# A change to a kernel

A Trainium2 kernel in Tile. Each change is traced through the code before it is run; then its result is given, and at the end why.

## The inputs

From the reference program:

~~~python
D_MODEL = 1024
BATCH = 1
SEQ = 256
DEPTH = 2
HEAD_DIM = 64
SB_HEADS = 8
MOBA_HEADS = 8
SB_WIDTH = SB_HEADS * HEAD_DIM
MOBA_WIDTH = MOBA_HEADS * HEAD_DIM
SB_Q_BLOCK = 128
MOBA_BLOCK = 256
MOBA_TOPK = 3
MOBA_Q_CHUNK = 128
ROPE_THETA = 500000.0
ROPE_DIM = HEAD_DIM // 4
D_FF = -(-8 * D_MODEL // (3 * 256)) * 256
DEEPNORM_ALPHA = (2 * DEPTH) ** 0.25
DEEPNORM_BETA = (8 * DEPTH) ** -0.25
LN_EPS = 1e-5
IN_COLS = 3 * SB_WIDTH + 3 * MOBA_WIDTH + 2 * D_MODEL
kernel_name = "hybrid_stickbreaking_moba_swiglu_deepnorm"
_drawn_inputs = setup_inputs
def setup_inputs(seed: int = 0) -> dict:
    key = jax.random.key(seed)
    ks = jax.random.split(key, 12)
    nrm = lambda k, shape, s: jax.random.normal(k, shape, jnp.float32) * s
    L = DEPTH
    return {
        "x": jax.random.normal(ks[0], (BATCH, SEQ, D_MODEL), jnp.float32),
        "w_in": nrm(ks[1], (L, D_MODEL, IN_COLS), D_MODEL ** -0.5),
        "w_branch_sb": nrm(ks[2], (L, SB_WIDTH, D_MODEL), SB_WIDTH ** -0.5),
        "w_branch_moba": nrm(ks[3], (L, MOBA_WIDTH, D_MODEL), MOBA_WIDTH ** -0.5),
        "w_out": nrm(ks[4], (L, D_MODEL, D_MODEL), D_MODEL ** -0.5 * DEEPNORM_BETA),
        "ln_mix_g": 1.0 + nrm(ks[5], (L, D_MODEL), 0.02),
        "ln_mix_b": nrm(ks[6], (L, D_MODEL), 0.02),
        "w_ffn_gate": nrm(ks[7], (L, D_MODEL, D_FF), D_MODEL ** -0.5),
        "w_ffn_up": nrm(ks[8], (L, D_MODEL, D_FF), D_MODEL ** -0.5),
        "w_ffn_down": nrm(ks[9], (L, D_FF, D_MODEL), D_FF ** -0.5 * DEEPNORM_BETA),
        "ln_ffn_g": 1.0 + nrm(ks[10], (L, D_MODEL), 0.02),
        "ln_ffn_b": nrm(ks[11], (L, D_MODEL), 0.02),
    }
def setup_inputs(seed=0):
    import zlib
    import numpy as np
    out = dict(_drawn_inputs(seed))
    spreads = {}
    factors = {}
    for name, (base, spread) in spreads.items():
        noise = np.random.default_rng([zlib.crc32(name.encode()), seed]).standard_normal(out[name].shape)
        drawn = base * np.exp(spread * noise) if base else spread * noise
        out[name] = __import__('jax').numpy.asarray(drawn.astype(out[name].dtype))
    for name, factor in factors.items():
        out[name] = (out[name] * factor).astype(out[name].dtype)
    return out
~~~

## The kernel

This version passes the check below. Parts that the changes do not touch are left out, as marked.

~~~python
from contextlib import ExitStack
import concourse.bass as bass
import concourse.tile as tile
from concourse import mybir
from concourse._compat import with_exitstack
F32 = mybir.dt.float32
F32R = mybir.dt.float32r
AF = mybir.ActivationFunctionType
OP = mybir.AluOpType
AX = mybir.AxisListType
PSUM = bass.MemoryType.PSUM
P = 128
DEPTH = 2
D = 1024
S = 256
KC = D // P
DH = 64
WIDTH = 512
NPAIR = 4
D_FF = 2816
NFC = D_FF // P
ROPE = 16
THETA = 500000.0
ALPHA = (2 * DEPTH) ** 0.25
EPS = 1e-5
NEG = -1e30
GCOLS = 1024
NG_LAYER = 122
DOWN = ((0, (4, 5), (6, 7), 1, (8, 9), 2, (10, 11), 3, (12, 13), 14, 15, 16, 17, 18, 19, 20, 21),
        (0, (4, 5), (6, 7), 1, (8, 9), 2, (10, 11), 3, (12, 13), 16, (14, 15), 17, 18, 19, 20, 21))
STEPS = [[e for d in down for e in
          ([("n", d)] if isinstance(d, int) else [("b", d[1]), ("a", d[0]), ("t", d[0]), ("u", d[0])])]
         for down in DOWN]
BASE = [sum(NG_LAYER - NFC + len(x) for x in STEPS[:l]) for l in range(DEPTH + 1)]
EARLY = [*range(8), 8, 14, 9, 15, 20, 24, 21, 25, *range(10, 14), *range(16, 20), 22, 23, *range(26, 40)]
NACT = 12
NWIDE = 2
NTOK_FC = 4
class Weave:
    def __init__(self):
        self.t = self.act_t = self.dve_t = self.pool_t = 0.0
        self.sides = []
        self.busy = False
    def act(self, e, n, f, *args, **kw):
        f(*args, **kw)
        self.act_t = max(self.act_t, e) + n / 1200.0 + ACT_FIXED
        return self.act_t + HOP
    def dve(self, e, n, f, *args, **kw):
        f(*args, **kw)
        self.dve_t = max(self.dve_t, e) + n / 960.0 + DVE_FIXED
        return self.dve_t + HOP
    def pool(self, e, f, *args, **kw):
        f(*args, **kw)
        self.pool_t = max(self.pool_t, e) + 0.3
        return self.pool_t + HOP
    def add(self, gen, due=0.0, last=False):
        side = [gen, due]
        self.sides.insert(len(self.sides) if last or not self.sides else len(self.sides) - 1, side)
        return side
    def _step(self, side):
        self.busy = True
        try:
            side[1] = next(side[0])
        except StopIteration:
            self.sides.remove(side)
        self.busy = False
    def tick(self):
        if self.busy:
            return
        for side in list(self.sides):
            while side in self.sides and side[1] <= self.t:
                self._step(side)
    def start(self, gen):
        side = self.add(gen)
        if not self.busy:
            self._step(side)
        return side
    def finish(self, sides):
        left = [s for s in sides if s in self.sides]
        while left:
            side = min(left, key=lambda s: s[1])
            self._step(side)
            left = [s for s in left if s in self.sides]
class WeightStream:
    def __init__(self, nc, pool, w, total, weave, rings):
        self.nc, self.pool, self.w, self.total, self.weave = nc, pool, w, total, weave
        self.loaded, self.split = 0, NWHOLE
        self.done = -1
        self.current = 0
        self.rings = rings
        self._lay()
        self.dma_t = 1.7
        self.raw, self.parts, self.there, self.ready, self.dma = {}, {}, {}, {}, {}
    def _lay(self):
        self.place, self.after, there, c = [], [], [], 0
# ... lines 96 to 108 left out
    def _pieces(self, g):
        if kind(g) == "a":
            return [slice(0, 512)]
        n = 2 if g < 4 else 1
        c = GCOLS // n
        return [slice(i * c, (i + 1) * c) for i in range(n)]
    def load(self, upto, between=lambda g, i: None):
        while self.loaded < self.total:
# ... lines 117 to 127 left out
            t = self.pool.tile([P, GCOLS], F32, tag="raw", name=f"raw{g}", bufs=NRAW)
# ... lines 129 to 135 left out
    def by_dma(self, g):
        l, r = where(g)
        return r < NG_LAYER - NFC and r in BY_DMA[l] or self.aside(g)
    def aside(self, g):
        l, r = where(g)
        r -= NG_LAYER - NFC
        return r >= 0 and STEPS[l][r][0] == "n" and STEPS[l][r][1] in ASIDE[l]
    def put_aside(self, l, places):
        for g, parts in zip(filter(self.aside, range(BASE[l], BASE[l + 1])), places):
            self.parts[g] = parts
            self.dma[g] = self.weave.add(self.dma_line(g), self.weave.t)
    def dma_line(self, g):
        nc, weave = self.nc, self.weave
        hi, lo = self.parts[g]
        nc.gpsimd.dma_start(hi, self.w[place(g)], max_dma_last_dim=4096)
        yield weave.t + DMA_HI
        if self.aside(g):
            e = weave.pool(weave.t, nc.gpsimd.tensor_scalar, lo, hi.bitcast(F32), -1.0, None, op0=OP.mult) + 2.7
        else:
            e = weave.act(weave.t, GCOLS, nc.scalar.mul, lo, hi.bitcast(F32), -1.0)
        yield e
        nc.gpsimd.dma_start(lo, self.w[place(g)], accum_op=OP.add, max_dma_last_dim=4096)
        self.ready[g] = weave.t + DMA_LO
    def line(self):
        nc, weave = self.nc, self.weave
# ... lines 161 to 203 left out
    def piece(self, g, i, e):
        if i == 0:
            self.parts[g] = tuple(ring[:, self.place[g]:self.place[g] + GCOLS] for ring in self.rings)
        (hi, lo), t, sl = self.parts[g], self.raw[g], self._pieces(g)[i]
        n = sl.stop - sl.start
        e = self.weave.act(e, n, self.nc.scalar.copy, hi[:, sl], t[:, sl])
        self.ready[g] = self.weave.dve(e, n, self.nc.vector.tensor_sub, lo[:, sl], t[:, sl], hi[:, sl].bitcast(F32))
        if sl.stop == GCOLS:
            self.raw.pop(g)
            self.split += 1
            self.load(g + 1 + NRAW)
    def used(self, g):
        self.done = max(self.done, g)
    def take(self, g):
        self.current = max(self.current, g)
        while self.split <= g:
            self.weave._step(self.side)
        while g in self.dma and g not in self.ready:
            self.weave._step(self.dma[g])
        self.weave.t = max(self.weave.t, self.ready[g])
        return self.parts[g]
LINES = 64
RING = 10 * GCOLS + LINES
NRAW = 6
NWHOLE = 1
START = (("x00", 4.4), ("x10", 5.4), ("x01", 6.4), ("w10", 6.4), ("w11", 7.4), ("x11", 7.4), ("w20", 8.2), ("x02", 9.0),
         ("w21", 9.7), ("x12", 10.3), ("w30", 11.0), ("w31", 11.7))
BY_DMA = ((18, 23, 28, 33, 38), (18, 23, 28, 33, 38))
ASIDE = ((), ())
X_AFTER = {(2, 0): (0, 2), (2, 1): (1, 2)}
NSPLIT = 10
HOLD = (8, 5)
FINE = 4
N_WARM = 8
LEAD = 2
DMA_HI = 6.0
DMA_LO = 6.5
BACKLOG = 0.37
HOP = 0.21
ACT_FIXED = 0.08
DVE_FIXED = 0.06
MARGIN = 0.29
LATE = 1.8
def place(g):
    l, r = where(g)
    if r >= NG_LAYER - NFC:
        r = NG_LAYER - NFC + STEPS[l][r - (NG_LAYER - NFC)][1]
    return l * NG_LAYER + (EARLY[r] if r < len(EARLY) else r)
def where(g):
    l = sum(g >= b for b in BASE[1:-1])
    return l, g - BASE[l]
def kind(g):
    l, r = where(g)
    return "n" if r < NG_LAYER - NFC else STEPS[l][r - (NG_LAYER - NFC)][0]
def shift(r):
    if 8 <= r < 16 or 24 <= r < 48 or 64 <= r < 100:
        return 16
    return 0
@with_exitstack
def hybrid_trunk_kernel(ctx: ExitStack, tc: tile.TileContext, w, xT_in, x_in, ln_in,
                        ident_in, mask_in, rope_in, out):
    nc = tc.nc
    big = ctx.enter_context(tc.tile_pool(name="big", bufs=1))
    wpool = ctx.enter_context(tc.tile_pool(name="wpool", bufs=1))
    acts = ctx.enter_context(tc.tile_pool(name="acts", bufs=NACT))
    const = ctx.enter_context(tc.tile_pool(name="const", bufs=1))
    work = ctx.enter_context(tc.tile_pool(name="work", bufs=1))
    small = ctx.enter_context(tc.tile_pool(name="small", bufs=2))
    psM = ctx.enter_context(tc.tile_pool(name="psM", bufs=2, space=PSUM))
    psC = ctx.enter_context(tc.tile_pool(name="psC", bufs=2, space=PSUM))
    psB = ctx.enter_context(tc.tile_pool(name="psB", bufs=2, space=PSUM))
    ctx.enter_context(tc.manual_schedule())
    def unit(name, shape, dt=F32):
        return acts.tile(shape, dt, tag="u4", name=name)
    def pair_tiles(name, shape):
        return tuple(unit(f"{name}_{n}", shape, F32R) for n in ("hi", "lo"))
    def small_work(name, shape):
        return work.tile(shape, F32, tag="T", name=name, bufs=3)
    def wide_work(name, dt=F32):
        return work.tile([P, 2, 2, 384], dt, tag="A", name=name, bufs=NWIDE)
    def bankM(name, shape):
        return psM.tile(shape, F32, tag="M", name=name)
    def bankC(name, shape):
        held.append(weave.t)
        return psC.tile(shape, F32, tag="C", name=name)
    taken, held = [False], [0.0, 0.0]
    def turnC(n=1):
        while max(held[-2:][:n]) > weave.t:
            yield weave.t + 0.1
    def holdC(n=1):
        held[-n:] = [1e9] * n
        return range(len(held) - n, len(held))
    def freeC(own, e):
        for i in own:
            held[i] = e
    def banksB(name):
        return psB.tile([P, 2, 512], F32, tag="B", name=name)
    def turnB():
        while taken[0]:
            yield weave.t + 0.1
        taken[0] = True
    few = big.tile([P, 32], F32, name="few")
    zero, mhalf = few[:, 0:1], few[:, 1:2]
    xT_hi = big.tile([P, KC, S], F32R, name="xT_hi")
    xT_lo = big.tile([P, KC, S], F32R, name="xT_lo")
    xs = [big.tile([P, D], F32, name=f"x{t}") for t in range(2)]
    whi = big.tile([P, RING], F32R, name="whi")
    rope = big.tile([P, 2, 2, ROPE], F32, name="rope")
    wlo = big.tile([P, RING], F32R, name="wlo")
    weave = Weave()
    ws = WeightStream(nc, wpool, w, BASE[-1], weave, (whi, wlo))
    act, dve, pool = weave.act, weave.dve, weave.pool
    xT_raw = [unit(f"xT_raw{t}", [P, KC, P]) for t in range(2)]
    ident = const.tile([P, P], F32, name="ident")
    ends = const.tile([P, 384], F32, name="ends")
    mask = const.tile([P, 2, P], F32, name="mask")
    warm = small.tile([P, 1], F32, tag="nmu", name="warm")
    nc.gpsimd.memset(ends, 0.0)
    nc.gpsimd.memset(ends[:, P - 1::2 * P], 1.0)
    nc.vector.memset(zero, 0.0)
    nc.vector.memset(mhalf, -0.5)
    busy = bankC("busy", [P, P])
    for i in range(N_WARM):
        nc.tensor.matmul(busy, zero.to_broadcast([P, P]), zero.to_broadcast([P, P]), start=True, stop=True)
    def load_xT(t, ks, queue):
        queue.dma_start(xT_raw[t][:, ks, :], xT_in[:, t, ks, :])
    def split_xT(t, ks, e):
        n = (ks.stop - ks.start) * P
        hi = xT_hi[:, ks, t * P:(t + 1) * P]
        e = act(e, n, nc.scalar.copy, hi, xT_raw[t][:, ks, :])
        dve(e, n, nc.vector.tensor_sub, xT_lo[:, ks, t * P:(t + 1) * P], xT_raw[t][:, ks, :], hi.bitcast(F32))
    kcs = [slice(0, 2), slice(2, 4), slice(4, 8)]
    ws.side = weave.add(ws.line(), last=True)
    for t, k in ((0, 0), (1, 0), (0, 1), (1, 1)):
        load_xT(t, kcs[k], nc.scalar)
    nc.scalar.activation(warm, zero, AF.Sigmoid)
    def between(g, i):
        if (g, i) in X_AFTER:
            t, k = X_AFTER[g, i]
            load_xT(t, kcs[k], nc.sync)
    ws.load(4, between)
    for (kind, a, b), e in START:
        if kind == "x":
            split_xT(int(a), kcs[int(b)], e)
        else:
            ws.piece(int(a), int(b), e)
    weave.t = 4.5
    def late_loads():
        nc.sync.dma_start(ident, ident_in)
        nc.sync.dma_start(rope, rope_in)
        nc.sync.dma_start(mask, mask_in)
        yield 60.0
        for t in range(2):
            nc.sync.dma_start(xs[t], x_in[t * P:(t + 1) * P, :])
    weave.add(late_loads(), 12.0)
    def mm(o, a, b, start, stop):
        nc.tensor.matmul(o, a, b, start=start, stop=stop)
        n = 1
        for d in b.shape[1:]:
            n *= d
        weave.t += (max(n, 256) / 2400.0 + 0.002) * a.shape[0] / P
    def mm3(o, s_hi, s_lo, m_hi, m_lo, start, stop):
        mm(o, s_hi, m_hi, start, False)
        mm(o, s_hi, m_lo, False, False)
        mm(o, s_lo, m_hi, False, stop)
        weave.tick()
    def transpose(o, a):
        nc.tensor.transpose(o, a, ident)
        weave.t += 0.11
    def pe_after(e):
        weave.t = max(weave.t, e)
    def pe_done():
        return weave.t + HOP
    def split_line(hi, lo, src, n, e):
        e = act(e, n, nc.scalar.copy, hi, src)
        yield e
        return dve(e, n, nc.vector.tensor_sub, lo, src, hi.bitcast(F32))
    def split_to(hi, lo, src, n):
        return weave.start(split_line(hi, lo, src, n, pe_done()))
    def whole(o, g, t, first):
        raw = ws.raw[g].rearrange("p (k c) -> p k c", k=2)
        for k in range(2):
            nc.tensor.matmul(o, xT_raw[t][:, 2 * g + k, :], raw[:, k, :], start=first and k == 0, stop=False)
            weave.t += 4 * WIDTH / 2400.0
            weave.tick()
    def tok_major(o, g, t, first, last, k0):
        if g < NWHOLE:
            return whole(o, g, t, first)
        hi, lo = ws.take(g)
        hi = hi.rearrange("p (k c) -> p k c", k=2)
        lo = lo.rearrange("p (k c) -> p k c", k=2)
        for k in range(2):
            ts = slice(t * P, (t + 1) * P)
            mm3(o, xT_hi[:, k0 + k, ts], xT_lo[:, k0 + k, ts], hi[:, k, :], lo[:, k, :],
                first and k == 0, last and k == 1)
    def both_tokens(name, g0, put):
        acc = [banksB(f"{name}{t}")[:, 0, :] if g0 == 4 else bankM(f"{name}{t}", [P, WIDTH]) for t in range(2)]
        order = ((0, 0), (1, 0), (0, 1), (1, 1), (0, 2), (1, 2), (0, 3)) if g0 <= 4 else \
            ((0, 0), (0, 1), (0, 2), (1, 0), (1, 1), (0, 3), (1, 2))
        for t, k in order + ((1, 3),):
            tok_major(acc[t], g0 + k, t, k == 0, k == 3, 2 * k)
            if t == 1:
                ws.used(g0 + k)
            if k == 3:
                put(t, acc[t])
    def feat_major(o, g):
        hi, lo = ws.take(g)
        hi = hi.rearrange("p (k c) -> p k c", k=KC)
        lo = lo.rearrange("p (k c) -> p k c", k=KC)
        for k in range(KC):
            mm3(o, hi[:, k, :], lo[:, k, :], xT_hi[:, k, :], xT_lo[:, k, :], k == 0, k == KC - 1)
        ws.used(g)
    def token_out(o, g, t, s_hi, s_lo, first, last):
        hi, lo = ws.take(g)
        ts = slice(t * P, (t + 1) * P)
        for c0, ps in o:
            cs = slice(c0, c0 + ps.shape[-1])
            mm3(ps, s_hi[:, ts], s_lo[:, ts], hi[:, cs], lo[:, cs], first, last)
    ROWS = [slice(h * DH, (h + 1) * DH) for h in range(2)]
    def scaled_line(hi, lo, src, n, c, e):
        e = act(e, n, nc.scalar.activation, hi, src, AF.Copy, scale=c)
        yield e
        return dve(e, n, nc.vector.scalar_tensor_tensor, lo, src, c, hi.bitcast(F32), op0=OP.mult, op1=OP.subtract)
    def rope_line(name, ps, t, put):
        tmp = small_work(f"{name}_tok{t}", [P, 8, DH])
        e = act(pe_done(), WIDTH, nc.scalar.copy, tmp, ps.rearrange("p (h d) -> p h d", d=DH))
        yield e
        half = ROPE // 2
        a = small.tile([P, 8, ROPE], F32, tag="ra", name=f"{name}_ra{t}", bufs=1)
        b = small.tile([P, 8, ROPE], F32, tag="rb", name=f"{name}_rb{t}", bufs=1)
        cc = rope[:, t, 0, None, :].to_broadcast([P, 8, ROPE])
        s0 = rope[:, t, 1, None, :half].to_broadcast([P, 8, half])
        s1 = rope[:, t, 1, None, half:].to_broadcast([P, 8, half])
        mul = nc.vector.tensor_mul
        dve(e, P, mul, a, tmp[:, :, :ROPE], cc)
        dve(e, P // 2, mul, b[:, :, :half], tmp[:, :, half:ROPE], s0)
        dve(e, P // 2, mul, b[:, :, half:], tmp[:, :, :half], s1)
        e = dve(e, 2 * P, nc.vector.tensor_add, tmp[:, :, :ROPE], a, b)
        yield e + MARGIN + (LATE if name == "l0qmb" else 0.0)
        yield from turnC()
        tp = bankC(f"{name}_tp{t}", [P, NPAIR, P])
        own = holdC()
        flat = tmp.rearrange("p h d -> p (h d)")
        pe_after(e)
        for p in range(NPAIR):
            transpose(tp[:, p, :], flat[:, p * P:(p + 1) * P])
        yield pe_done()
        e = yield from put(tp, slice(t * P, (t + 1) * P), pe_done())
        freeC(own, e)
    PARTS = ((0, P), (P, 384))
    def scores(name, q, k, m, p0):
        ss = [banksB(f"{name}_s{j}") for j in range(2)]
        for j, s in enumerate(ss):
            for qs, ks in ((slice(0, P), slice(0, P)), (slice(P, S), slice(0, S))):
                for n, (a, b) in enumerate(((0, 0), (0, 1), (1, 0))):
                    for h, r in enumerate(ROWS):
                        mm(s[:, h, qs.start:qs.start + ks.stop], q[a][r, p0 + j, qs], k[b][r, p0 + j, ks],
                           n == 0, n == 2)
        e = pe_done()
        yield e
        ends_ = []
        for s in ss:
            diag = s.rearrange("p h (a c) -> p h a c", c=256)[:, :, :, :P]
            ends_.append(dve(e, 512, nc.vector.tensor_add, diag, diag,
                             mask[:, m, None, None, :].to_broadcast([P, 2, 2, P])))
        return ss, ends_
    def weighted(name, d, wts, v, oT, es, due=None):
        yield max(es) + MARGIN
        pTs = [banksB(f"{name}_pT{j}") for j in range(2)]
        pe_after(max(es))
        for pT, wt in zip(pTs, wts):
            for h in range(2):
                for c in range(3):
                    cs = slice(c * P, (c + 1) * P)
                    transpose(pT[:, h, cs], wt[:, h, cs])
        e = pe_done()
        yield e
        for j in range(2):
            parts = work.tile([P, 2, 6, P], F32R, tag="A", name=f"{name}_p{j}", bufs=NWIDE)
            e = yield from split_line(parts[:, :, ::2], parts[:, :, 1::2],
                                      pTs[j][:, :, :384].rearrange("p h (a c) -> p h a c", c=P), 768, e)
            if j == 1:
                taken[0] = False
            weave.start(product_line(f"{name}_o{j}", 2 * d + j, parts, v, oT, e, due))
    def product_line(name, p, parts, v, oT, e, due):
        yield e + MARGIN
        while due is not None and len(due) < 2:
            yield weave.t + 0.1
        yield from turnC(2)
        pe_after(e)
        os = [bankC(f"{name}{h}", [P, 2, 2, P]) for h in range(2)]
        own = holdC(2)
        for h, o in enumerate(os):
            o = o.rearrange("p a n c -> p (a n c)")
            va, vb = (x[:, 2 * p + h].rearrange("p a c -> p (a c)") for x in v)
            mm(o, va, parts[:, h, :4].rearrange("p a c -> p (a c)"), True, False)
            mm(o[:, S:], vb, parts[:, h, 4:].rearrange("p a c -> p (a c)"), False, True)
        e = pe_done()
        yield e
        if not oT:
            oT.extend(pair_tiles(name[:4] + "o", [P, NPAIR, S]))
        low = small_work(f"{name}_low", [P, 2, 2, P])
        both = small_work(f"{name}_both", [P, 2, P])
        for h, o in enumerate(os):
            e = act(e, S, nc.scalar.copy, low[:DH, h], o[DH:, :, 0, :])
        yield e
        for h, o in enumerate(os):
            dve(e, S, nc.vector.tensor_add, low[:DH, h], o[:DH, :, 1, :], low[:DH, h])
        for h, o in enumerate(os):
            e = dve(e, S, nc.vector.tensor_add, both[ROWS[h]], o[:DH, :, 0, :], low[:DH, h])
        freeC(own, e)
        yield e
        both = both.rearrange("p a c -> p (a c)")
        yield from split_line(oT[0][:, p, :], oT[1][:, p, :], both, S, e)
    def sb_line(name, d, q, q_there, ps, v, oT, done):
        k = work.tile([P, 2, 2, S], F32R, tag="sbk", name=f"{name}k")
        k = [k[:, n] for n in range(2)]
        e = yield from split_line(*k, ps, WIDTH, pe_done())
        e = max(e, q_there[0])
        yield e + MARGIN
        yield from turnB()
        pe_after(e)
        ss, es = yield from scores(name, q, k, 0, 0)
        ws_, fs = [], []
        for s, e in zip(ss, es):
            yield e
            two = wide_work(f"{name}_kb{len(ws_)}")
            keep, beta = two[:, 0], two[:, 1]
            e1 = act(e, 768, nc.scalar.activation, keep, s[:, :, :384], AF.Sigmoid, scale=-1.0)
            e2 = act(e, 768, nc.scalar.activation, beta, s[:, :, :384], AF.Sigmoid)
            e1 = weave.pool(e1, nc.gpsimd.memset, keep[:, :, P - 1::2 * P], 0.0)
            ws_.append((keep, beta))
            fs.append((e1, e2))
        done.append(name)
        es = []
        for (keep, beta), (e1, e2) in zip(ws_, fs):
            yield e1
            for h in range(2):
                back = keep[:, h, ::-1]
                dve(e1, 2 * 384, nc.vector.tensor_tensor_scan, back, back, ends[:, ::-1], 1.0, OP.mult, OP.add)
            w, nxt = (x.rearrange("p h c -> p (h c)") for x in (beta, keep))
            es.append(dve(e2, 768, nc.vector.tensor_mul, w[:, :767], w[:, :767], nxt[:, 1:]))
        yield from weighted(name, d, [beta for _, beta in ws_], v, oT, es)
    def mb_line(name, d, q, k, v, oT, before, done, scored):
        while len(before) < 2:
            yield weave.t + 0.1
        while len(scored) < d:
            yield weave.t + 0.1
        yield from turnB()
        scored.append(name)
        ss, es = yield from scores(name, q, k, 1, 2 * d)
        work_, fs = [], []
        for s, e in zip(ss, es):
            nmax = small.tile([P, 2, 2], F32, tag="nmax", name=f"{name}_nmax{len(fs)}")
            for n, (a, b) in enumerate(PARTS):
                e = dve(e, 2 * (b - a), nc.vector.tensor_reduce, nmax[:, :, n], s[:, :, a:b],
                        axis=AX.X, op=OP.max, negate=True)
            work_.append((s, nmax))
            fs.append(e)
        exs, es = [], []
        for (s, nmax), e in zip(work_, fs):
            yield e
            ssum = small.tile([P, 2, 2], F32, tag="ssum", name=f"{name}_ssum{len(es)}")
            ex = wide_work(f"{name}_e{len(es)}")[:, 0]
            for h in range(2):
                for n, (a, b) in enumerate(PARTS):
                    e = act(e, b - a + 300, nc.scalar.activation, ex[:, h, a:b], s[:, h, a:b], AF.Exp,
                            bias=nmax[:, h, n:n + 1], accum_out=ssum[:, h, n:n + 1])
            exs.append((ex, ssum))
            es.append(e)
        done.append(name)
        fs = []
        for (ex, ssum), e in zip(exs, es):
            yield e
            rec = small.tile([P, 2, 2], F32, tag="rec", name=f"{name}_rec{len(fs)}")
            e = dve(e, 32, nc.vector.reciprocal, rec, ssum)
            for n, (a, b) in enumerate(PARTS):
                e = dve(e, 2 * (b - a), nc.vector.tensor_mul, ex[:, :, a:b], ex[:, :, a:b],
                        rec[:, :, n:n + 1].to_broadcast([P, 2, b - a]))
            fs.append(e)
        yield from weighted(name, d, [ex for ex, _ in exs], v, oT, fs, scored)
    halves = [slice(h * 512, (h + 1) * 512) for h in range(2)]
    def residual(e, x, cs, ps, sum_out=None, scale=ALPHA, op=OP.add):
        return dve(e, cs.stop - cs.start, nc.vector.scalar_tensor_tensor, x[:, cs], x[:, cs], scale, ps,
                   op0=OP.mult, op1=op, accum_out=sum_out)
    def scale_shift(e, x, cols, sub, op, scale, g, b, e_scale, between=lambda: None):
        for c in cols:
            dve(e, c.stop - c.start, nc.vector.scalar_tensor_tensor, x[:, c], x[:, c], sub, g[:, c],
                op0=op, op1=OP.mult)
        between()
        for c in cols:
            e = dve(e_scale, c.stop - c.start, nc.vector.scalar_tensor_tensor, x[:, c], x[:, c], scale,
                    b[:, c], op0=OP.mult, op1=OP.add)
            yield c, e
    def norm_line(name, t, junk, gb, scale=ALPHA):
        x = xs[t]
        st = small.tile([P, 2], F32, tag="st", name=f"{name}_st{t}")
        nmu = small.tile([P, 1], F32, tag="nmu", name=f"{name}_nmu{t}")
        ve = small.tile([P, 1], F32, tag="ve", name=f"{name}_ve{t}")
# ... lines 603 to 610 left out
        ends = [e for _, e in scale_shift(e, x, halves, nmu, OP.add, ve, *gb, e2)]
# ... lines 612 to 626 left out
    def last_first(name, junk, gb):
        x = xs[0]
        st = small.tile([P, 2], F32, tag="st", name=f"{name}_st0")
        nmu = small.tile([P, 1], F32, tag="nmu", name=f"{name}_nmu0")
        ve = small.tile([P, 1], F32, tag="ve", name=f"{name}_ve0")
# ... lines 632 to 643 left out
        def rest(c):
            dve(e2, 512, nc.vector.scalar_tensor_tensor, y[:, c], y[:, c], ve, b[:, c], op0=OP.mult, op1=OP.add)
            nc.sync.dma_start(out[:P, c], y[:, c])
        return rest
    def last_second(name, banks, gb, down, first_rest):
        x = xs[1]
        st = small.tile([P, 3, 6], F32, tag="bn", name=f"{name}_bn1", bufs=1)
        mv = small.tile([P, 2], F32, tag="mv", name=f"{name}_mv1", bufs=1)
        ve = small.tile([P, 1], F32, tag="ve", name=f"{name}_ve1")
# ... lines 653 to 655 left out
        down([(0, first)])
        residual(pe_done(), x, cols[0], first, scale=1.0)
        dve(0.0, 512, nc.vector.bn_stats, st[:, 0, :], x[:, cols[0]])
        first_rest(halves[0])
        down([(512, second)], NFC - HOLD[-1], NFC - FINE, last=False)
        down([(512, second[:, :256])], NFC - FINE)
        residual(pe_done(), x, cols[1], second[:, :256], scale=1.0)
        dve(0.0, 256, nc.vector.bn_stats, st[:, 1, :], x[:, cols[1]])
        residual(pe_done(), x, cols[2], second[:, 256:], scale=1.0)
        down([(768, rest)], NFC - FINE, first=True)
        dve(pe_done(), 256, nc.vector.tensor_add, x[:, cols[2]], x[:, cols[2]], rest)
        e = dve(0.0, 256, nc.vector.bn_stats, st[:, 2, :], x[:, cols[2]])
        e = dve(e, 16, nc.vector.bn_aggr, mv, st[:, :len(cols), :])
        e2 = pool(e, nc.gpsimd.tensor_scalar, ve, mv[:, 1:2], EPS, None, op0=OP.add)
        e2 = pool(e2, nc.gpsimd.tensor_tensor, ve, ve, mhalf, op=OP.pow)
        for c, _ in scale_shift(e, x, cols, mv[:, 0:1], OP.subtract, ve, *gb, e2, lambda: first_rest(halves[1])):
            nc.sync.dma_start(out[P:, c], x[:, c])
    def v_parts(name):
        return [unit(f"{name}{t}", [P, 2 * NPAIR, 2, DH], F32R) for t in range(2)]
    def split_v(v, ps):
        split_to(v[:, :, 0, :], v[:, :, 1, :], ps.rearrange("p (h c) -> p h c", c=DH), WIDTH)
    def load_gb(l, i):
        tiles = []
        for j in range(2):
            tiles.append(unit(f"ln{l}{i}{j}", [P, D]))
        def late():
            for j, a in enumerate(tiles):
                nc.sync.dma_start(a, ln_in[4 * l + 2 * i + j].partition_broadcast(P))
        return tiles, late
    norms = []
    for l in range(DEPTH):
        G = BASE[l]
        L = f"l{l}"
        v_sb = v_parts(L + "vsb")
        q_mb = pair_tiles(f"{L}qmb", [P, NPAIR, S])
        def put_qmb(tp, ts, e):
            return scaled_line(*(q[:, :, ts] for q in q_mb), tp, WIDTH, 0.125, e)
        ropes = []
        def put_v(t, ps):
            split_v(v_sb[t], ps)
        def put_q(t, ps):
            ropes.append(weave.start(rope_line(L + "qmb", ps, t, put_qmb)))
        if l == 0:
            both_tokens(f"{L}pv", G, put_v)
            both_tokens(f"{L}pq", G + 4, put_q)
        else:
            for t in range(2):
                weave.finish(norms[:t + 1])
                pe_after(xT_ready[t])
                for j, put in enumerate((put_v, put_q)):
                    ps = bankM(f"{L}pvq{j}{t}", [P, WIDTH])
                    for i in range(4):
                        g = G + 4 * j + i
                        tok_major(ps, g, t, i == 0, i == 3, 2 * i)
                        if t == 1:
                            ws.used(g)
                    put(t, ps)
        sides, sigmoids, exps, gates, waiting = [], [], [], [], []
        o_sb, o_mb, scored = [], [], []
        def sb_pairs(d, g):
            q = work.tile([P, 2, 2, S], F32R, tag="sbq", name=f"{L}sbq{d}")
            q, there = [q[:, n] for n in range(2)], [0.0]
            def q_line(ps):
                there[0] = 1e9
                there[0] = yield from scaled_line(*q, ps, WIDTH, 0.125, pe_done())
            for n, name in enumerate("qk"):
                ps = bankM(f"{L}p{name}{d}", [P, 2, S])
                for j in range(2):
                    feat_major(ps[:, j, :], g + 2 * n + j)
                if n == 0:
                    first = weave.start(q_line(ps))
            weave.finish([first])
            sides.append(weave.start(sb_line(f"{L}sb{d}", d, q, there, ps, v_sb, o_sb, sigmoids)))
        def gate(c, g):
            if c % 2 == 0:
                gates.append(unit(f"{L}gate{c // 2}", [P, 2, 2, S]))
            ps = bankM(f"{L}pg{c}", [P, 2, S])
            for b in range(2):
                feat_major(ps[:, b, :], g + b)
            dst = gates[c // 2][:, c % 2]
            if len(exps) == 2:
                act(pe_done(), 512, nc.scalar.activation, dst, ps, AF.Sigmoid)
            else:
                act(pe_done(), 512, nc.scalar.copy, dst, ps)
                waiting.append(dst)
        sb_pairs(0, G + 8)
        sb_pairs(1, G + 12)
        k_mb = pair_tiles(f"{L}kmb", [P, NPAIR, S])
        def put_kmb(tp, ts, e):
            return split_line(*(k[:, :, ts] for k in k_mb), tp, WIDTH, e)
        both_tokens(f"{L}pk", G + 16, lambda t, ps: ropes.append(weave.start(rope_line(L + "kmb", ps, t, put_kmb))))
        v_mb = v_parts(L + "vmb")
        both_tokens(f"{L}pu", G + 20, lambda t, ps: split_v(v_mb[t], ps))
        gate(0, G + 24)
        weave.finish(ropes)
        for d in range(2):
            sides.append(weave.add(mb_line(f"{L}mb{d}", d, q_mb, k_mb, v_mb, o_mb, sigmoids, exps, scored)))
        for c in range(1, KC):
            gate(c, G + 24 + 2 * c)
        weave.finish(sides)
        for dst in waiting:
            act(0.0, 512, nc.scalar.activation, dst, dst, AF.Sigmoid)
        gb, late = load_gb(l, 0)
        m_t = [pair_tiles(f"{L}m{i}", [P, 4, S]) for i in range(2)]
        def m_parts(c):
            return m_t[c // 4][0][:, c % 4, :], m_t[c // 4][1][:, c % 4, :]
        for c in range(KC):
            g = G + 40 + c
            hi, lo = ws.take(g)
            hi = hi.rearrange("p (b k n) -> p b k n", b=2, k=4)
            lo = lo.rearrange("p (b k n) -> p b k n", b=2, k=4)
            ps = bankM(f"{L}pb{c}", [P, 2, S])
            for b, o in enumerate((o_sb, o_mb)):
                for k in range(4):
                    mm3(ps[:, b, :], hi[:, b, k, :], lo[:, b, k, :],
                        o[0][:, k, :], o[1][:, k, :], k == 0, k == 3)
            ws.used(g)
            mt = small_work(f"{L}mt{c}", [P, 2, S])
            dve(pe_done(), 512, nc.vector.tensor_mul, mt, gates[c // 2][:, c % 2], ps)
            e = dve(0.0, S, nc.vector.tensor_add, mt[:, 0, :], mt[:, 0, :], mt[:, 1, :])
            weave.add(split_line(*m_parts(c), mt[:, 0, :], S, e), e)
            if c == 3:
                late()
        norms = []
        for t in range(2):
            acc = banksB(f"{L}pw{t}")
            for c in range(KC):
                token_out([(512 * h, acc[:, h, :]) for h in range(2)], G + 48 + c, t, *m_parts(c), c == 0, c == KC - 1)
                if t == 1:
                    ws.used(G + 48 + c)
            norms.append(weave.start(norm_line(f"{L}a", t, acc, gb)))
        h_t = [pair_tiles(f"{L}h{i}", [P, 4, S]) for i in range((NFC + 3) // 4)]
        def h_parts(c):
            return h_t[c // 4][0][:, c % 4, :], h_t[c // 4][1][:, c % 4, :]
        def h_line(name, ps, j, t):
            sg = small_work(name, [P, 256])
            e = act(pe_done(), 256, nc.scalar.activation, sg, ps[:, :256], AF.Sigmoid)
            yield e
            dve(e, 256, nc.vector.tensor_mul, sg, sg, ps[:, :256])
            e = dve(e, 256, nc.vector.tensor_mul, sg, sg, ps[:, 256:])
            yield e + MARGIN
            tp = bankC(name + "T", [P, 2, P])
            pe_after(e)
            for i in range(2):
                transpose(tp[:, i, :], sg[:, i * P:(i + 1) * P])
            ts = slice(t * P, (t + 1) * P)
            e = pe_done()
            yield e
            yield from split_line(h_t[0][0][:, 2 * j:2 * j + 2, ts], h_t[0][1][:, 2 * j:2 * j + 2, ts], tp, 256, e)
# ... lines 805 to 807 left out
        def sums_line(i, e):
# ... lines 809 to 816 left out
            elif i < 4:
                both = work.tile([P, 2, 2, S], F32R, tag=("sbq", "sbk")[i - 2],
# ... lines 819 to 848 left out
        sides = []
# ... lines 850 to 870 left out
        banks = [[(512 * h, a[:, h, :]) for h in range(2)] for a in acc]
# ... lines 872 to 881 left out
        def into(o, s_hi, s_lo, m_hi, m_lo, last=False):
            mm3(o, s_hi, s_lo, m_hi, m_lo, not any(o is b for b in begun), last)
            begun.append(o)
        def chunk(part, g, c, t, first=None, last=False):
            hi, lo = ws.take(g)
            ts = slice(t * P, (t + 1) * P)
            s_hi, s_lo = h_parts(c)
            for c0, ps in part:
                cs = slice(c0, c0 + ps.shape[-1])
                if first is None:
                    into(ps, s_hi[:, ts], s_lo[:, ts], hi[:, cs], lo[:, cs])
                else:
                    mm3(ps, s_hi[:, ts], s_lo[:, ts], hi[:, cs], lo[:, cs], first, last)
# ... lines 895 to 948 left out
            def down(part, c0=NFC - HOLD[l], c1=NFC, first=False, last=True, t=t):
                for c in range(c0, c1):
                    chunk(part, g + c - NFC + HOLD[l], DOWN[l][c - NFC], t, first and c == c0, last and c == NFC - 1)
                    if t == 1:
                        ws.used(g + c - NFC + HOLD[l])
                weave.finish([combine])
# ... lines 955 to 965 left out
    def blk(wt, k0, nk, c0, n):
        return wt[k0 * P:(k0 + nk) * P, c0:c0 + n].reshape(nk, P, n).transpose(1, 0, 2)
# ... lines 968 to 973 left out
    qk = [[blk(w_in, 0, KC, c0 + p * P, P) for c0 in (0, 512)] for p in range(NPAIR)]
    k_mb, v_mb = ([blk(w_in, 2 * i, 2, c0, 512) for i in range(4)] for c0 in (2048, 2560))
# ... lines 976 to 995 left out
    mb = np.where(i[None, :] <= i[:, None], f(0), f(NEG)).astype(f)
# ... lines 997 to 999 left out
    cos, sin = np.cos(ang), np.sin(ang)
    rope = np.stack([np.concatenate([cos, cos], 1), np.concatenate([-sin, sin], 1)], axis=1)
    rope = rope.reshape(2, P, 2, ROPE).transpose(1, 0, 2, 3)
    return ident, mask, rope.astype(f)
_OUTS = [((1, S, D), "float32")]
def kernel(**inputs):
# ... lines 1006 to 1012 left out
    ident, mask, rope = _constants()
# ... lines 1014 to 1023 left out
    for name, v in named.items():
        v = _np.ascontiguousarray(v)
        arrays[f"in_{name}_dram"] = v
        args.append(nc.dram_tensor(f"in_{name}_dram", v.shape, _mybir.dt.from_np(v.dtype), kind="ExternalInput").ap())
    outs = []
    for i, (shape, dtype) in enumerate(_OUTS):
        dt = _mybir.dt.from_np(_np.dtype(dtype))
        outs.append(nc.dram_tensor(f"out_{i}_dram", shape, dt, kind="ExternalOutput").ap())
# ... lines 1032 to 1036 left out
~~~

## The check

Each version is built for the chip and then run in the instruction-level simulator with its race detector on. The run must end, and the outputs must be finite and agree with the reference within bounds. A version can fail by a data race, a semaphore race, a deadlock, NaN or inf, wrong values, a read of memory that it has not written, or a refusal by the build. The simulator fills memory that was never written with NaN and refuses most reads of bytes that still belong to an earlier tile. Tile gives a tile its slot at its first write; tiles of one tag take their slots in the order in which the code first writes them, while other ready work may be reordered; a deadlock over slots is found when the kernel is built. The race detector takes semaphore waits and drains, with what follows from them, as order. Queue order serves between TensorE's matmuls and transposes, except in the row-tile case below; on another engine it does not order a compute instruction's write after an earlier compute instruction's read, whatever the distance. It also counts as data races, when nothing orders them, two engines on one PSUM bank and 32-partition quadrant, reads included; two matmuls from different row tiles of one tiling mode into one bank and quadrant; and two Pool instructions in which different Q7 cores both read or both write the same 16 partitions, the cores being counted from each operand's start partition. A wait on an engine's compute instruction covers its earlier compute instructions. Most reads of SBUF or PSUM bytes last written under another tensor's name are refused, padding included.

## Change 1, to the kernel above

~~~diff
--- before.py
+++ after.py
@@ -5,6 +5,7 @@
 from concourse._compat import with_exitstack
 F32 = mybir.dt.float32
 F32R = mybir.dt.float32r
+BF16 = mybir.dt.bfloat16
 AF = mybir.ActivationFunctionType
 OP = mybir.AluOpType
 AX = mybir.AxisListType
@@ -32,10 +33,12 @@
           ([("n", d)] if isinstance(d, int) else [("b", d[1]), ("a", d[0]), ("t", d[0]), ("u", d[0])])]
          for down in DOWN]
 BASE = [sum(NG_LAYER - NFC + len(x) for x in STEPS[:l]) for l in range(DEPTH + 1)]
-EARLY = [*range(8), 8, 14, 9, 15, 20, 24, 21, 25, *range(10, 14), *range(16, 20), 22, 23, *range(26, 40)]
+EARLY = [*range(4), *range(16, 20), 8, 14, 9, 15, 20, 24, 21, 25, *range(4, 8), *range(10, 14), 22, 23,
+         *range(26, 40)]
 NACT = 12
 NWIDE = 2
 NTOK_FC = 4
+TURNED = DH + ROPE
 class Weave:
     def __init__(self):
         self.t = self.act_t = self.dve_t = self.pool_t = 0.0
@@ -238,6 +241,7 @@
 LEAD = 2
 DMA_HI = 6.0
 DMA_LO = 6.5
+DMA_TURN = 4.2
 BACKLOG = 0.37
 HOP = 0.21
 ACT_FIXED = 0.08
@@ -256,7 +260,7 @@
     l, r = where(g)
     return "n" if r < NG_LAYER - NFC else STEPS[l][r - (NG_LAYER - NFC)][0]
 def shift(r):
-    if 8 <= r < 16 or 24 <= r < 48 or 64 <= r < 100:
+    if 8 <= r < 48 or 64 <= r < 100:
         return 16
     return 0
 @with_exitstack
@@ -315,7 +319,8 @@
     act, dve, pool = weave.act, weave.dve, weave.pool
     xT_raw = [unit(f"xT_raw{t}", [P, KC, P]) for t in range(2)]
     ident = const.tile([P, P], F32, name="ident")
-    ends = const.tile([P, 384], F32, name="ends")
+    ends = const.tile([P, 384], BF16, name="ends")
+    turn = const.tile([P, 2, S], F32, name="turn")
     mask = const.tile([P, 2, P], F32, name="mask")
     warm = small.tile([P, 1], F32, tag="nmu", name="warm")
     nc.gpsimd.memset(ends, 0.0)
@@ -424,32 +429,42 @@
         e = act(e, n, nc.scalar.activation, hi, src, AF.Copy, scale=c)
         yield e
         return dve(e, n, nc.vector.scalar_tensor_tensor, lo, src, c, hi.bitcast(F32), op0=OP.mult, op1=OP.subtract)
-    def rope_line(name, ps, t, put):
-        tmp = small_work(f"{name}_tok{t}", [P, 8, DH])
-        e = act(pe_done(), WIDTH, nc.scalar.copy, tmp, ps.rearrange("p (h d) -> p h d", d=DH))
+    def turn_tables():
+        tab = small_work("tab", [P, 2, 2, P])
+        nc.gpsimd.memset(tab[:, 0], 1.0)
+        nc.gpsimd.memset(tab[:, 1], 0.0)
+        for n in range(2):
+            for t in range(2):
+                nc.gpsimd.tensor_copy(tab[:, n, t].rearrange("p (h d) -> p h d", d=DH)[:, :, :ROPE],
+                                      rope[:, t, n, None, :].to_broadcast([P, 2, ROPE]))
+        yield weave.t + 3.0
+        yield from turnC()
+        tp = bankC("turn_tp", [P, 2, 2, P])
+        own = holdC()
+        for n in range(2):
+            for t in range(2):
+                transpose(tp[:, n, t], tab[:, n, t])
+        e = act(pe_done(), 512, nc.scalar.copy, turn, tp.rearrange("p n t c -> p n (t c)"))
+        freeC(own, e)
+    def rope_line(name, ps, raw, dst, c, there, key):
+        other = dst[:, 0].bitcast(F32)
+        e = act(pe_done(), WIDTH, nc.scalar.activation, raw, ps, AF.Copy, scale=c)
         yield e
         half = ROPE // 2
-        a = small.tile([P, 8, ROPE], F32, tag="ra", name=f"{name}_ra{t}", bufs=1)
-        b = small.tile([P, 8, ROPE], F32, tag="rb", name=f"{name}_rb{t}", bufs=1)
-        cc = rope[:, t, 0, None, :].to_broadcast([P, 8, ROPE])
-        s0 = rope[:, t, 1, None, :half].to_broadcast([P, 8, half])
-        s1 = rope[:, t, 1, None, half:].to_broadcast([P, 8, half])
-        mul = nc.vector.tensor_mul
-        dve(e, P, mul, a, tmp[:, :, :ROPE], cc)
-        dve(e, P // 2, mul, b[:, :, :half], tmp[:, :, half:ROPE], s0)
-        dve(e, P // 2, mul, b[:, :, half:], tmp[:, :, :half], s1)
-        e = dve(e, 2 * P, nc.vector.tensor_add, tmp[:, :, :ROPE], a, b)
-        yield e + MARGIN + (LATE if name == "l0qmb" else 0.0)
+        for o, i, n in ((0, half, half), (half, 0, half), (ROPE, ROPE + half, DH - half), (TURNED - half, DH, half)):
+            nc.sync.dma_start(other[o:o + n], raw[i:i + n])
+        yield weave.t + DMA_TURN
+        e = weave.t
         yield from turnC()
-        tp = bankC(f"{name}_tp{t}", [P, NPAIR, P])
+        t2 = bankC(f"{name}_t2", [P, 2, S])
         own = holdC()
-        flat = tmp.rearrange("p h d -> p (h d)")
-        pe_after(e)
-        for p in range(NPAIR):
-            transpose(tp[:, p, :], flat[:, p * P:(p + 1) * P])
-        yield pe_done()
-        e = yield from put(tp, slice(t * P, (t + 1) * P), pe_done())
+        cos, sin = (turn[:TURNED, n, None, :].to_broadcast([TURNED, 2, S]) for n in range(2))
+        dve(e, WIDTH, nc.vector.tensor_mul, t2[:TURNED], other[:TURNED], sin)
+        dve(e, WIDTH, nc.vector.tensor_mul, raw[:TURNED], raw[:TURNED], cos)
+        e = dve(e, WIDTH, nc.vector.tensor_add, raw[:TURNED], raw[:TURNED], t2[:TURNED])
         freeC(own, e)
+        yield e
+        there[key] = yield from split_line(dst[:, 0], dst[:, 1], raw, WIDTH, e)
     PARTS = ((0, P), (P, 384))
     def scores(name, q, k, m, p0):
         ss = [banksB(f"{name}_s{j}") for j in range(2)]
@@ -544,14 +559,15 @@
             w, nxt = (x.rearrange("p h c -> p (h c)") for x in (beta, keep))
             es.append(dve(e2, 768, nc.vector.tensor_mul, w[:, :767], w[:, :767], nxt[:, 1:]))
         yield from weighted(name, d, [beta for _, beta in ws_], v, oT, es)
-    def mb_line(name, d, q, k, v, oT, before, done, scored):
-        while len(before) < 2:
+    def mb_line(name, d, q, k, there, v, oT, before, done, scored):
+        while len(before) < 2 or len(scored) < d or not {("q", d), ("k", d)} <= there.keys():
             yield weave.t + 0.1
-        while len(scored) < d:
-            yield weave.t + 0.1
+        e = max(there["q", d], there["k", d])
+        yield e + MARGIN
         yield from turnB()
         scored.append(name)
-        ss, es = yield from scores(name, q, k, 1, 2 * d)
+        pe_after(e)
+        ss, es = yield from scores(name, q, k, 1, 0)
         work_, fs = [], []
         for s, e in zip(ss, es):
             nmax = small.tile([P, 2, 2], F32, tag="nmax", name=f"{name}_nmax{len(fs)}")
@@ -686,24 +702,20 @@
     for l in range(DEPTH):
         G = BASE[l]
         L = f"l{l}"
-        v_sb = v_parts(L + "vsb")
-        q_mb = pair_tiles(f"{L}qmb", [P, NPAIR, S])
-        def put_qmb(tp, ts, e):
-            return scaled_line(*(q[:, :, ts] for q in q_mb), tp, WIDTH, 0.125, e)
-        ropes = []
+        v_sb, v_mb = v_parts(L + "vsb"), v_parts(L + "vmb")
         def put_v(t, ps):
             split_v(v_sb[t], ps)
-        def put_q(t, ps):
-            ropes.append(weave.start(rope_line(L + "qmb", ps, t, put_qmb)))
+        def put_u(t, ps):
+            split_v(v_mb[t], ps)
         if l == 0:
             both_tokens(f"{L}pv", G, put_v)
-            both_tokens(f"{L}pq", G + 4, put_q)
+            both_tokens(f"{L}pu", G + 4, put_u)
         else:
             for t in range(2):
                 weave.finish(norms[:t + 1])
                 pe_after(xT_ready[t])
-                for j, put in enumerate((put_v, put_q)):
-                    ps = bankM(f"{L}pvq{j}{t}", [P, WIDTH])
+                for j, put in enumerate((put_v, put_u)):
+                    ps = bankM(f"{L}pvu{j}{t}", [P, WIDTH])
                     for i in range(4):
                         g = G + 4 * j + i
                         tok_major(ps, g, t, i == 0, i == 3, 2 * i)
@@ -740,16 +752,29 @@
                 waiting.append(dst)
         sb_pairs(0, G + 8)
         sb_pairs(1, G + 12)
-        k_mb = pair_tiles(f"{L}kmb", [P, NPAIR, S])
-        def put_kmb(tp, ts, e):
-            return split_line(*(k[:, :, ts] for k in k_mb), tp, WIDTH, e)
-        both_tokens(f"{L}pk", G + 16, lambda t, ps: ropes.append(weave.start(rope_line(L + "kmb", ps, t, put_kmb))))
-        v_mb = v_parts(L + "vmb")
-        both_tokens(f"{L}pu", G + 20, lambda t, ps: split_v(v_mb[t], ps))
+        if l == 0:
+            weave.add(turn_tables(), weave.t)
+        qk, there = {}, {}
+        for n, (name, c) in enumerate((("q", 0.125), ("k", 1.0))):
+            banks = [bankM(f"{L}p{name}mb{d}", [P, 2, S]) for d in range(2)]
+            raw = unit(f"{L}{name}mb_raw", [P, 2, 2, S])
+            for i in range(4):
+                hi, lo = (x.rearrange("p (k c) -> p k c", k=2) for x in ws.take(G + 16 + 4 * n + i))
+                for p in range(NPAIR):
+                    ps = banks[p // 2]
+                    for k in range(2):
+                        cs = slice(p * P, (p + 1) * P)
+                        mm3(ps[:, p % 2, :], hi[:, k, cs], lo[:, k, cs], xT_hi[:, 2 * i + k, :], xT_lo[:, 2 * i + k, :],
+                            i == 0 and k == 0 and p % 2 == 0, i == 3 and k == 1 and p % 2 == 1)
+                    if i == 3 and p % 2 == 1:
+                        d = p // 2
+                        qk[name, d] = unit(f"{L}{name}mb{d}", [P, 2, 2, S], F32R)
+                        weave.start(rope_line(f"{L}{name}mb{d}", ps, raw[:, d], qk[name, d], c, there, (name, d)))
+                ws.used(G + 16 + 4 * n + i)
+        for d in range(2):
+            q, k = ([qk[name, d][:, n] for n in range(2)] for name in "qk")
+            sides.append(weave.add(mb_line(f"{L}mb{d}", d, q, k, there, v_mb, o_mb, sigmoids, exps, scored)))
         gate(0, G + 24)
-        weave.finish(ropes)
-        for d in range(2):
-            sides.append(weave.add(mb_line(f"{L}mb{d}", d, q_mb, k_mb, v_mb, o_mb, sigmoids, exps, scored)))
         for c in range(1, KC):
             gate(c, G + 24 + 2 * c)
         weave.finish(sides)
~~~

### Trace

1. The hunks, in order.
- `BF16` is defined.
- `EARLY` is reordered: stream positions 4-7 map to stored groups 16-19, 16-19 to 4-7, 20-23 to 10-13.
- `TURNED = DH + ROPE` = 80; `DMA_TURN` = 4.2.
- `shift` returns 16 for r 16-23 as well.
- `ends` becomes BF16; new const tile `turn` [128,2,256] F32.
- New `turn_tables`: Pool writes `tab` (tag "T"), four transposes into tag "C", ScalarE copy to `turn`.
- `rope_line` is rewritten feature-major: ScalarE copy to `raw`, four SBUF-to-SBUF DMAs into `other`, three VectorE ops through `t2` (tag "C"), split into `dst`.
- `mb_line` waits on `there` and scores with `p0` = 0.
- `v_mb` moves to stream G+4; q and k projections use two "M" banks each; units `raw` and `qk` take tag "u4".

2. Does the stream still deliver the right weights? Old `EARLY`: positions 4-7 gave 4-7 (`put_qmb`), 16-19 gave 10-13 (`pk`), 20-23 gave 16-19 (`pu`). New: `put_u` at G+4 gets 16-19 (v), `G + 16 + 4 * n + i` gets 4-7 for q and 10-13 for k. The list has 4+4+8+4+4+2+14 = 40 entries. `k_mb` is `blk(w_in, 2 * i, 2, c0, 512)`, layout (k=2, c=512), which matches `hi[:, k, cs]` with `xT_hi[:, 2 * i + k, :]`. The use of `shift` lies in `_lay`, left out.

3. Accumulation in `banks`. Each is [128,2,256] fp32 = 2048 bytes, one bank, with two groups in disjoint columns. At i=0, p=0, k=0 start is true. At i=0, p=1, k=0 start is false, and columns 256-511 have their bits cleared by p=0, so they are overwritten. p=2 starts bank 1. At i=3, p=1, k=1 the group stops. The Trainium skill, "PSUM — Partial Sum Buffer", gives this idiom: `first_mm` only on the first matmul in the bank, with disjoint columns. The sums are right.

4. `turn_tables`. `tab` is [128,2,2,128]; n=0 is filled with 1, n=1 with 0, then columns h*64..h*64+15 get cos or signed sin. All Pool operands start at partition 0 over 128 partitions, so each Q7 core keeps its own 16. After the transpose `turn[f, n, token]` holds cos/sin on rows 0-15 and 64-79, and 1/0 on rows 16-63. `rope` is written in `late_loads`, due at 12.0; `turn_tables` is added after both `sb_pairs`, 16 groups of matmuls later. It is inserted in `sides` ahead of the first `rope_line` and is due at once, its transposes 3.0 later, while the first `rope_line` starts at i=3, some 84 matmuls later. `turn` is written first in trace order.

5. The four DMAs, with half = 8:
- (0,8,8): `other[0:8]` from `raw[8:16]`.
- (8,0,8): `other[8:16]` from `raw[0:8]`.
- (16,24,56): `other[16:72]` from `raw[24:80]`, so rows 64-71 get rows 72-79; rows 16-63 meet sin 0.
- (72,64,8): `other[72:80]` from `raw[64:72]`.
Rows 0-79 are all written before `other[:TURNED]` is read. `raw[:, d]` is written on all 128 partitions by the activation. Rows 80-127 pass to the split unchanged, correctly. Row 0 gives raw0·cos − raw8·sin, as `b[:, :, :half]` did with `s0`.

6. VectorE operands. `tensor_mul(t2, other, sin)` has two SBUF inputs from partition 0 and a 4-byte PSUM output. The add has one PSUM input. `t2` rows 0-79 are written before the read. The DMAs read `raw` before the in-place multiply, a write after read on a tracked tile. `ends` holds 0 and 1, exact in bf16.

7. Which dtype do the writers of `dst[:, 0]` carry? `qk[name, d]` is F32R, and `dst[:, 0]` is the hi operand read by `mm(... q[a][r, p0 + j, qs] ...)`. It now has two writers: four DMAs through `other = dst[:, 0].bitcast(F32)`, then `split_line`'s ScalarE copy at F32R over all 128 partitions. Every printed write of a matmul's F32R operand in the passing code is made at F32R, among them `nc.scalar.copy, hi`, `tensor_sub, lo`, and `nc.gpsimd.dma_start(hi, ...)`. `bitcast(F32)` appears there only on inputs. The Trainium skill, "DMA: Bandwidth & Descriptors", states that a float32r destination always casts and that casting is SWDGE only. The bitcast makes `nc.sync` legal as a plain copy, but it puts unrounded fp32 writes into a tile consumed as float32r. The later copy covers the same bytes. Whether the build judges by tile or by last writer, the Trainium skill does not say. The suspicion stays open, as a build-time one.

8. Slots of tag "u4", 12 buffers. Layer 0's units up to the branch loop: `xT_raw` 0-1 (released after the first groups), `v_sb` 2, `v_mb` 2, q raw, q0, q1, k raw, k0, k1, `o_sb` 2, `gates` 4, `o_mb` 2. Old peak: v_sb 2, q 2, k 2, v_mb 2, o_sb 2, gates: 12 with two gates, further ones after v_sb is released. New: v 4 + raw 2 + qk 4 = 10, plus `o_sb` 2 = 12 before `gate(0)`. q raw is released after q1's split; `v_sb` after sb1's products. `gate(0)` is traced straight after the k loop. q1's DMAs were traced about 96 matmuls (10 units) earlier against `DMA_TURN` 4.2, so its remaining steps precede `gate(0)` unless `turnC` holds them. Gate unit 1 needs k raw or `v_sb` freed, about six groups after k1 starts. The margins are thin but the count does not force a cycle.

9. Tag "M", 2 buffers. q bank 0 takes the slot of sb1's q bank, bank 1 that of sb1's k bank, both read at the start of their lines. The k banks need the q banks' only reader, the activation, traced at once by `weave.start`. `gate(0)` follows likewise. No cycle arises.

10. Tag "C". `t2` is taken after `turnC()`, and all three VectorE ops and `freeC` follow with no yield. Only VectorE touches that bank. `product_line` in MoBA waits while `len(due) < 2`, and d=1 needs `there`, which its rope lines set without tag "B".

11. Removed waits. `weave.finish(ropes)` is replaced by `{("q", d), ("k", d)} <= there.keys()`, set only after `split_line` returns, so scores are traced after hi and lo are written. `q[a][r, 0 + j, qs]` indexes the pair within bank d. The scale 0.125 is exact.

12. Space per partition: `turn` +2048, `ends` −768, `ra` and `rb` −1024, net +256 bytes. The total cannot be formed from the printed lines.

13. Weighing. Indices, rotation, accumulation and trace order hold (steps 2-6, 9-11). Two risks remain: the F32-typed DMA writes into a float32r matmul operand (step 7), met at build, and a slot cycle on "u4" (step 8), which depends on trace timing and was not shown. The first is present on every schedule and breaks the pattern of every other printed writer of such tiles, so it ranks first. The forecast is a refusal by the build, with a pass the next likeliest result.

Verdict before the run: the build refuses it (chance of passing: 36 in 100).

### Result

The version read memory that it had not written, or went out of bounds.

~~~text
RuntimeError: Attempt to read data for sbuf tensor l0mbo_hi_1452 (id: 109) accessed memory that's potentially conflicting with
  - l0kmb_raw_827 (line 281, id: 75)
~~~

## Trying a fix

The message names a read of `l0mbo_hi` in bytes last written as `l0kmb_raw`; both are "u4" units. `product_line` writes `l0mbo_hi` one pair at a time at its very end, and the merge matmuls read all four pairs through `o[0][:, k, :]`. `weighted` only starts the product lines. They are not in `sides`, so `weave.finish(sides)` can return with the last of them untraced, and the four `mm3` over `o_sb` add about 1.3 to the clock before the first read. The change replaced `weave.finish(ropes)` before the gates from c = 1 on by waits on `there` inside `mb_line`, which lets MoBA run late enough to expose this. The repair must trace every product before the merge matmuls that read it. `weave.finish` alone could spin in `turnC`, because it does not advance `weave.t`; `there` has the same weakness. A loop that advances the clock and ticks all sides serves both.

~~~diff
--- before.py
+++ after.py
@@ -380,4 +380,9 @@
     def pe_done():
         return weave.t + HOP
+    products = []
+    def settle(sides):
+        while any(s in weave.sides for s in sides + products):
+            weave.t = max(weave.t, min(s[1] for s in weave.sides))
+            weave.tick()
     def split_line(hi, lo, src, n, e):
         e = act(e, n, nc.scalar.copy, hi, src)
@@ -500,5 +505,5 @@
             if j == 1:
                 taken[0] = False
-            weave.start(product_line(f"{name}_o{j}", 2 * d + j, parts, v, oT, e, due))
+            products.append(weave.start(product_line(f"{name}_o{j}", 2 * d + j, parts, v, oT, e, due)))
     def product_line(name, p, parts, v, oT, e, due):
         yield e + MARGIN
@@ -778,5 +783,5 @@
         for c in range(1, KC):
             gate(c, G + 24 + 2 * c)
-        weave.finish(sides)
+        settle(sides)
         for dst in waiting:
             act(0.0, 512, nc.scalar.activation, dst, dst, AF.Sigmoid)
~~~

All pairs of `o_sb` and `o_mb` are now written in trace order before the merge reads them, in both layers, and the rope lines can advance while `mb_line` waits. No tile is added, so space and slot counts stay. The new risk is the moved clock: the left-out `line` of the weight stream and later timed steps may be traced in another order, and a slot cycle or a fault in layer 1 may show. A pass is more likely than not. Chance of passing: 73 in 100.

The patched version passed the check.

The run confirms that tracing every product line before the merge ends the refused read; the patched version was not run on a chip. By the code the same join holds in both layers. It also adds order that the fault did not call for: the first `o_sb` matmuls, which read no MoBA product, are now traced behind the last products. That the waits on `there` made MoBA late enough is inferred from the code; the weave's times were not printed. That `settle(sides)` was needed for the parent lines is not proven. The merge's `weave.add(split_line(*m_parts(c), ...))` is likewise unjoined before `token_out` and could be mended too.

## Why change 1 failed

The rule comes from the code and the message: a read traced before its writer sees whatever the slot then holds, here an earlier tile's bytes. The passing kernel has the same unjoined lines, and only weave timing protected them: the products happened to be traced before the reads, likely during the gate loop (timing not run). By the code, a chip would be harmed too: the matmul would consume leftover k values.

The trace in hindsight. No step visited the reads of `o_mb` in the branch loop. Step 11 checked that `there` replaces `weave.finish(ropes)` for the scores' inputs. It did not ask whether `weave.finish(sides)` covers everything downstream of a later-starting `mb_line`. Step 8 listed `o_mb` among the "u4" tiles but looked only for a cycle. The "trace order" that step 13 said holds was thus not established for the products.

Step 7's suspicion, ranked first as "present on every schedule", was no refusal. The build accepted the DMAs through `dst[:, 0].bitcast(F32)`, and the patched version leaves those lines alone; their behaviour on a chip is not run. The slot cycle of step 8 did not occur. The counts of 84 matmuls in step 4, 96 in step 8 and +256 bytes in step 12 recount correctly.

To carry over. When a change delays a producer or brings a reader forward in a hand-woven generator schedule, check for each tile written that the line tracing the write is itself joined before the first read, or that a condition set after the write, as `there` is, holds the read back. Lines started from inside another line are not covered by finishing the parent.
